# A change to a kernel

A Trainium2 kernel in raw Bass. Each change is traced through the code before it is run; then its result is given, and at the end why.

## The inputs

From the reference program:

~~~python
D_MODEL = 1024
BATCH = 1
SEQ = 256
DEPTH = 1
DEC_BATCH = 8
DEC_SEQ = 1
PAST_LEN = 2048
PAGE_SIZE = 128
D_MIX = D_MODEL
CONV_CH = D_MIX // 2
CONV_WIDTH = 31
GDN_HEADS = 4
GDN_DK = 128
GDN_DV = 128
GDN_QK = GDN_HEADS * GDN_DK
GDN_V = GDN_HEADS * GDN_DV
QKV_CH = 2 * GDN_QK + GDN_V
SHORT_CONV = 4
GDN_CHUNK = 64
N_MEM = 256
X_HEADS = 4
X_HEAD_DIM = D_MODEL // X_HEADS
N_EXPERTS = 32
TOP_K = 4
D_EXPERT = D_MODEL
SWIGLU_LIMIT = 7.0
SWIGLU_ALPHA = 1.702
NORM_EPS = 1e-6
OFF_QKV = 2 * CONV_CH
OFF_Z = OFF_QKV + QKV_CH
OFF_A = OFF_Z + GDN_V
OFF_B = OFF_A + GDN_HEADS
P_IN = OFF_B + GDN_HEADS
kernel_name = 'hymba_conformer_gdn_moe_step'
~~~

The reference program's inputs, by name, type and shape:

~~~text
x_prompt: float32 [1, 256, 1024]
mem_prompt: float32 [1, 256, 1024]
x_sample: float32 [8, 1, 1024]
state_conformer_conv: float32 [1, 8, 30, 512]
state_gdn_conv: float32 [1, 8, 3, 1536]
state_gdn: float32 [1, 8, 4, 128, 128]
cache_mem_k: float32 [1, 8, 256, 4, 256]
cache_mem_v: float32 [1, 8, 256, 4, 256]
w_in: float32 [1, 1024, 3080]
b_glu: float32 [1, 1024]
w_dw: float32 [1, 31, 512]
b_dw: float32 [1, 512]
ln_g: float32 [1, 512]
ln_b: float32 [1, 512]
w_sc: float32 [1, 4, 1536]
a_log: float32 [1, 4]
dt_bias: float32 [1, 4]
g_onorm: float32 [1, 128]
w_out: float32 [1, 1024, 1024]
g_mix: float32 [1, 1024]
g_xattn: float32 [1, 1024]
g_mem: float32 [1, 1024]
w_xq: float32 [1, 1024, 1024]
w_mk: float32 [1, 1024, 1024]
w_mv: float32 [1, 1024, 1024]
w_xo: float32 [1, 1024, 1024]
g_moe: float32 [1, 1024]
w_router: float32 [1, 1024, 32]
b_router: float32 [1, 32]
w_gu: float32 [1, 32, 1024, 2048]
b_gu: float32 [1, 32, 2048]
w_dn: float32 [1, 32, 1024, 1024]
b_dn: float32 [1, 32, 1024]
g_final: float32 [1024]
~~~

## The kernel

This version passes the check below. Parts that the changes do not touch are left out, as marked.

~~~python
import math
from contextlib import ExitStack
import concourse.bass as bass
from concourse import mybir
ALU = mybir.AluOpType
ACT = mybir.ActivationFunctionType
AX = mybir.AxisListType
F32 = mybir.dt.float32
I32 = mybir.dt.int32
U32 = mybir.dt.uint32
P = 128
def pre_moe_jobs(levels, sample_groups):
# ... lines 13 to 47 left out
    jobs += [("s_attn", 1), ("attn", 6), ("attn", 7), ("s_attn_t",)]
    jobs += [("xo", d) for d in range(8)]
    jobs += [("logits",), ("moe_norm",), ("logits_t",), ("h_tok", 0), ("h_tok", 1)] + [("h_tok", i) for i in range(2, 6)]
    jobs += [("position",)]
    return jobs
def bass_hymba_step(nc, a, outs):
# ... lines 54 to 57 left out
    TP = x_prompt.shape[1]
    TS = x_sample.shape[0]
    T = TP + TS
    D = x_prompt.shape[2]
    KT = D // P
    NT = TP // P
    H = st_gdn.shape[2]
    BH = TS * H
    E = w_gu.shape[1]
# ... lines 67 to 76 left out
    SLOTS = 64
    RANKED = SLOTS - x_sample.shape[0]
# ... lines 79 to 82 left out
    NG = BH // GROUP
    ROWS = [(0, 0, P), (1, P, P), (2, TP, TS)]
    with ExitStack() as ctx:
        def sb(name, shape, dt=F32):
            t = ctx.enter_context(nc.sbuf_tensor(name, shape, dt))
            return t[tuple(slice(None) for _ in shape)]
        sems = {}
        def sem(name):
            if name not in sems:
                sems[name] = ctx.enter_context(nc.semaphore(name))
            return sems[name]
# ... lines 94 to 112 left out
        def wait_filled(eng, *key):
            eng.wait_ge(sem(f"filled{job(key) % 8}"), uses(key))
        def wait_drained(eng, *key):
            eng.wait_ge(sem(f"drained{job(key) % 8}"), uses(key))
        ring = sb("ring", [P, 12, 2048])
        region_m = sb("region_m", [P, 8192])
        region_p = sb("region_p", [P, 10560])
        scratch = ring[:, 8:12, :].rearrange("p s n -> p (s n)")
        def carve(base, at, n, dims=None, **sizes):
            v = base[:, at:at + n]
            return v.rearrange(dims, **sizes) if dims else v
        ident = sb("ident", [P, P])
        tri = sb("tri", [P, P])
# ... lines 126 to 144 stand in the diff
        x_tok = carve(region_m, 0, 3 * D, "p (t d) -> p t d", t=3)
        x_sq = carve(region_m, 3 * D, 3 * D, "p (t d) -> p t d", t=3)
        u_raw = carve(region_p, 0, QF * (HS + T), "p (f t) -> p f t", f=QF)
        qkv = carve(region_p, 3204, QF * T, "p (f t) -> p f t", f=QF)
        rows = carve(region_p, 3204, 2 * P, "p (a n) -> p a n", a=2)
        glu = carve(region_p, 6372, CF * (HC + T), "p (f t) -> p f t", f=CF)
        conv = carve(region_p, 7548, CF * T, "p (f t) -> p f t", f=CF)
        zg = carve(region_p, 8604, H * T, "p (f t) -> p f t", f=H)
        masks = carve(region_p, 9660, LEVELS * P, "p (l n) -> p l n", l=LEVELS)
        short_rows = scratch[0:TS * HS, 0:QF * P]
        short_hist = carve(scratch, 1536, QF * TS * HS, "p (f b j) -> p f b j", f=QF, b=TS)
        mix_sq = mix
# ... lines 157 to 164 left out
        s_state = [carve(base, 0, BH * P // 2, "p (c n) -> p c n", c=BH // 2) for base in (region_p, scratch)]
# ... lines 166 to 169 left out
        memT = carve(region_m, 0, KT * NMEM, "p (c t) -> p c t", c=KT)
        mkT = carve(region_m, 2048, KT * NMEM, "p (c t) -> p c t", c=KT)
        mem_tok = carve(region_p, 3204, 2 * D, "p (t d) -> p t d", t=2)
        mk_tok = carve(region_m, 4096, 2 * D, "p (t d) -> p t d", t=2)
        mv_tok = carve(region_m, 6144, 2 * D, "p (t d) -> p t d", t=2)
        qT = carve(region_p, 0, KT * T, "p (c t) -> p c t", c=KT)
        oT = carve(region_p, 2112, KT * T, "p (c t) -> p c t", c=KT)
        probs = carve(region_p, 4224, 2048, "p (t h m) -> p t h m", t=NT, h=XH)
        pT = carve(region_p, 6272, 2048, "p (h u t) -> p h u t", h=XH, u=2)
        q_bc = carve(region_p, 6272, 4096, "p (s n) -> p s n", s=4)
# ... lines 180 to 186 stand in the diff
        qk_s = rn[:, 1, P:P + 64].rearrange("p (m f j) -> p m f j", m=2, f=2 * H)
        v_s = rn[:, 1, P + 64:P + 64 + BH]
        s_prod = [carve(region_p, 2112 + 512 * m, 512) for m in range(2)]
        v_blocks = carve(region_p, 5252, 8 * P, "p (r n) -> p r n", r=8)
        s_pr = mix[0:BH, 0, 0:NMEM]
        q_s = mix[0:TS, 2:6, :].rearrange("p a b -> p (a b)")[:, 0:D]
        s_attn_rows = mix[:, 2:4, :].rearrange("p a b -> p (a b)")[:, 0:512]
        s_pT = mix[:, 6:8, :].rearrange("p a b -> p (a b)")[:, 0:2 * TS * BH].rearrange("p (m b c) -> p m b c", m=2, b=TS)
        x2_sq = carve(region_p, 2112, KT * T)
        x3_sq = carve(region_p, 0, KT * T)
        g_bc = mix.rearrange("p a b -> p (a b)")[:, 0:D]
        final = [banks[:, 1024:2048], banks[:, 3072:4096]]
        final_s = banks[:, 0:256]
        g_s = mix.rearrange("p a b -> p (a b)")[:, D:D + 256]
        xs_pad = rn.rearrange("p a b -> p (a b)")[:, 0:256].rearrange("p (d b) -> p d b", d=KT)
        ys = sig.rearrange("p a b -> p (a b)")[:, 0:256]
        sq_s = sig.rearrange("p a b -> p (a b)")[:, 256:512]
        sq_p = hT.rearrange("p a b -> p (a b)")
        h_tok = carve(region_p, 0, 3 * D, "p (t d) -> p t d", t=3)
        y_out = carve(region_p, 0, 3 * D, "p (t d) -> p t d", t=3)
# ... lines 207 to 216 left out
        sel = carve(region_p, 4000, 3 * SLOTS, "p (t s) -> p t s", t=3)
        gsel = carve(region_p, 4192, 3 * P, "p (t s) -> p t s", t=3)
        scat = carve(region_p, 4576, T)
        one_hot = carve(region_p, 4840, SLOTS)
# ... lines 221 to 227 left out
        act_t = carve(region_p, 8488, 512, "p (c m) -> p c m", c=4)
        bias_sb = carve(region_p, 9000, D)
        n_quads_i = sb("n_quads_i", [P, 1], I32)
        last_quad_i = sb("last_quad_i", [P, 1], I32)
        last_item_i = sb("last_item_i", [P, 1], I32)
        q_scratch = nc.dram_tensor("q_scratch", (TS, D), F32, kind="Internal").ap()
        PR = {}
        at = 0
        for name, n in (("mix", 8), ("xattn", 8), ("mem", 8), ("moe", 8), ("b_glu", 8),
# ... lines 237 to 241 left out
        def pcol(name, i):
            return par[:, 0, PR[name] + i:PR[name] + i + 1]
        def dw(tap, f):
            return par[:, 1, tap * CF + f:tap * CF + f + 1]
# ... lines 246 to 283 left out
        LAST = [("qkv", 3), ("qkv", 7), ("qkv", 11), ("z", 3), ("glu_b", 3), ("glu_a", 3), ("mk", 1), ("mk", 3),
                ("mv", 1), ("w_out", 3), ("w_out", 7), ("xq", 3), ("xq", 7), ("mv", 3), ("xo", 3), ("xo", 7)]
        def wslot(g):
            return ring[:, 2 * (g % 4):2 * (g % 4) + 2, :].rearrange("p s n -> p (s n)").rearrange(
                "p (k n) -> p k n", k=KT)
        block = ctx.enter_context(nc.Block())
        PIECES = 6
        NSLOT = 8
        UNROLL = 4
        def piece_src(e, s):
# ... lines 294 to 313 stand in the diff
        def _(sp):
            sp.dma_start(x_tok[:, 0, :], x_prompt[0, 0:P, :]).then_inc(sem("x0_in"), 16)
            sp.dma_start(x_tok[0:TS, 2, :], x_sample[:, 0, :]).then_inc(sem("xs_in"), 16)
            for k, s in ((0, "group0a"), (4, "group0")):
                sp.dma_start(wslot(0)[:, k:k + 4, :], w_in[0, k * P:(k + 4) * P, GROUPS[0][2]:GROUPS[0][2] + 512].rearrange(
                    "(k p) n -> p k n", p=P)).then_inc(sem(s), 16)
            sp.dma_start(wab[:, :, 0:2 * H], w_in[0, :, 3072:3080].rearrange("(k p) n -> p k n", p=P)).then_inc(
                sem("wab_in"), 16)
            sp.dma_start(short_rows, st_short[0].rearrange("b j c -> (b j) c")).then_inc(sem("short_in"), 16)
            sp.dma_start(dtb, dt_bias[0:1, :].to_broadcast([P, H])).then_inc(sem("ab_par"), 16)
            sp.dma_start(alog, a_log[0:1, :].to_broadcast([P, H])).then_inc(sem("ab_par"), 16)
            def load_kv(i):
# ... lines 326 to 339 left out
                src = (cache_k if i < TS else cache_v)[0, i % TS].rearrange("(t p) h d -> p t (h d)", p=P)
                sp.dma_start(kv[i % NKV], src).then_inc(sem(f"kv{i % NKV}"), 16)
            def param(row0, n, src):
                sp.dma_start(rows[row0:row0 + n, 0, :], src).then_inc(sem("param_in"), 16)
            for g, (_, w, c0) in enumerate(GROUPS):
# ... lines 345 to 360 left out
                    sp.dma_start(s_state[0], half[0]).then_inc(sem("s_state_in"), 16)
                    for c in range(NT):
                        wait_drained(sp, "qk", c)
                    sp.dma_start(s_state[1], half[1]).then_inc(sem("s_state_in"), 16)
                    wait_drained(sp, "k_tok", 1)
                    sp.dma_start(mem_tok, mem_prompt[0].rearrange("(t p) d -> p t d", p=P)).then_inc(sem("mem_in"), 16)
                if g >= 4:
                    wait_filled(sp, *LAST[g - 4])
                if g:
# ... lines 370 to 376 stand in the diff
                    wait_filled(sp, "s_attn", 1)
                elif n == 6:
                    for d in range(8):
# ... lines 380 to 405 stand in the diff
                sp.dma_start(g_s[32 * j:32 * (j + 1), :], src).then_inc(sem("g_bc_in"), 16)
            for t, r0, m in ROWS[0:NT]:
                sp.wait_ge(sem("y_rows_out"), t + 1)
                sp.dma_start(y_prompt[0, r0:r0 + P, :], y_out[:, t, :]).then_inc(sem("y_stored"), 16)
            sp.wait_ge(sem("ys_out"), 1)
            store_sample(sp, 3)
            sp.wait_ge(sem("y_stored"), 16 * (NT + 4))
        @block.gpsimd
        def _(pool):
# ... lines 415 to 424 left out
            pool.iota(iota[:, :], [[0, 2], [1, SLOTS]], 1, 0, allow_small_or_imprecise_dtypes=True).then_inc(
                sem("const0"), 1)
            pool.wait_ge(sem("const0"), 1)
            pool.memset(iota[:, :].rearrange("p (u s) -> p u s", u=2)[:, :, RANKED:SLOTS], -1e6)
# ... lines 429 to 454 left out
            pool.iota(iota_s, [[0, 2], [1, SLOTS]], 1, 0, allow_small_or_imprecise_dtypes=True).then_inc(
# ... lines 456 to 482 left out
            for b in range(TS):
                if b >= 4:
                    pool.wait_ge(sem("k_used"), b - 3)
                pool.dma_start(q_bc[:, b % 4, :], q_scratch[b:b + 1, :].to_broadcast([P, D])).then_inc(
# ... lines 487 to 493 left out
            pool.dma_start(bias_sb[0:E, :], b_gu[0, :, 0:D]).then_inc(sem("biases_in"), 16)
            pool.dma_start(bias_sb[E:2 * E, :], b_gu[0, :, D:2 * D]).then_inc(sem("biases_in"), 16)
# ... lines 496 to 498 left out
        def _(pe):
            def project(key, g, f, src, width, ready=None):
# ... lines 501 to 506 left out
                for k in range(KT):
# ... lines 508 to 511 left out
                    m = pe.matmul(ps(key)[:, 0:width], w[:, k, f * P:(f + 1) * P], src[:, k, 0:width],
                                  start=(k == 0), stop=(k == KT - 1))
# ... lines 514 to 528 left out
            def narrow(key, w, ready):
                open_bank(pe, key)
                for k in range(KT):
                    ready(k)
                    j = k % 4
                    m = pe.matmul(ps(key)[j * E:(j + 1) * E, 0:T], w[:, k, :], hT[:, k, :], start=(k < 4),
                                  stop=(k >= 4))
                filled(m, key)
            def fold_rows(key, src, n):
                open_bank(pe, key)
                wait_drained(pe, src)
                pe.wait_ge(sem("fold"), 1)
                for t, r0, m in ROWS:
                    ins = pe.matmul(ps(key)[0:m, n * t:n * t + n], folded[:, r0:r0 + m], fold[:, 0:n], start=True,
                                    stop=True)
                filled(ins, key)
            BUSY = {("x_t", 0): (4, 4), ("x_t", 2): (1, 1), ("x_t", 4): (1, 1), ("x_t", 6): (1, 1), ("x_root",): (3, 1),
                    ("qkv", 0): (4, 1), ("s_attn_t",): (1, 4), ("xo", 0): (3, 4)}
# ... lines 547 to 551 left out
            for key in sorted(JOB, key=JOB.get):
# ... lines 553 to 597 left out
                elif kind == "qkv":
                    project(key, key[1] // 4, key[1] % 4, hT, T, lambda k: pe.wait_ge(sem("h_mix"), k + 1))
                elif kind == "z":
                    project(key, 3, key[1], hT, T)
                elif kind == "glu_b":
                    project(key, 4, key[1], hT, T)
                elif kind == "glu_a":
                    project(key, 5, key[1], hT, T)
# ... lines 606 to 614 left out
                elif kind in ("decay_row", "beta_row"):
                    c = key[1]
                    src = (inv_x if kind == "decay_row" else inv_t)[c]
                    open_bank(pe, key)
                    pe.wait_ge(sem(kind), c + 1)
                    filled(pe.matmul(ps(key)[:, :], ones[:, :], src.rearrange("p h n -> p (h n)"), start=True,
# ... lines 621 to 716 left out
                elif kind == "s_decay":
                    open_bank(pe, key)
                    pe.wait_ge(sem("s_rhs"), 1)
                    filled(pe.matmul(ps(key)[:, 0:2 * BH], ones[0:TS, :], s_rhs[0:TS, :], start=True, stop=True), key)
                elif kind == "s_kq":
                    open_bank(pe, key)
                    pe.wait_ge(sem("s_kq"), 1)
                    filled(pe.matmul(ps(key)[:, 0:BH], ones[:, :], s_kq[:, :], start=True, stop=True), key)
                elif kind in ("s_krow", "s_vrow"):
                    open_bank(pe, key)
                    pe.wait_ge(sem("k_pad" if kind == "s_krow" else "v_pad"), 1)
                    src = k_pad if kind == "s_krow" else v_pad
                    filled(pe.transpose(ps(key)[:, 0:P], src.rearrange("p j r -> p (j r)"), ident[:, :]), key)
# ... lines 730 to 740 left out
                elif kind == "s_rd":
                    open_bank(pe, key)
                    pe.wait_ge(sem("pick"), 1)
                    rd = ps(key)[:, 0:2 * BH].rearrange("p (b h k) -> p b h k", b=TS, h=H)
# ... lines 745 to 766 left out
                elif kind in ("mk", "mv"):
# ... lines 768 to 771 left out
                    for k in range(KT):
                        wait_drained(pe, "mem_t", k)
                        ins = pe.matmul(ps(key)[:, :], memT[:, k, t * P:(t + 1) * P], wslot(g)[:, k, :],
                                        start=(k == 0), stop=(k == KT - 1))
# ... lines 776 to 786 left out
                elif kind == "o_norm":
# ... lines 788 to 790 left out
                    filled(pe.matmul(ps(key)[:, 0:T], ones[:, :], mix[:, h, :], start=True, stop=True), key)
# ... lines 792 to 822 left out
                elif kind == "w_out":
# ... lines 824 to 826 left out
                    project(key, 9 + key[1] // 4, key[1] % 4, mix, T)
                elif kind == "x_norm":
                    token_sums(key, x2_sq, "x2_sum", 4)
                elif kind == "xq":
                    project(key, 11 + key[1] // 4, key[1] % 4, hT, T)
                elif kind == "q_s":
# ... lines 833 to 835 left out
                    for k in range(KT):
                        pe.wait_ge(sem("h_xattn"), k + 1)
                        for h in range(XH):
                            c0 = (h % 2) * XD
                            ins = pe.matmul(ps(key)[32 * h:32 * h + TS, 0:XD], hT[:, k, TP:T],
                                            wslot(11 + h // 2)[:, k, c0:c0 + XD], start=(k == 0), stop=(k == KT - 1))
# ... lines 842 to 875 left out
                elif kind == "s_score_t":
                    open_bank(pe, key)
                    pe.wait_ge(sem("k_used"), TS)
                    for m in range(2):
                        ins = pe.transpose(ps(key)[0:BH, m * P:(m + 1) * P], s_sc[:, m, :], ident[:, :])
                    filled(ins, key)
                elif kind == "s_prob_t":
                    open_bank(pe, key)
                    pe.wait_ge(sem("s_probs"), 1)
                    for m in range(2):
                        ins = pe.transpose(ps(key)[:, m * BH:(m + 1) * BH], s_pr[:, m * P:(m + 1) * P],
                                           ident[0:BH, 0:BH])
                    filled(ins, key)
                elif kind == "s_attn":
                    open_bank(pe, key)
                    wait_drained(pe, "s_prob_t")
                    for b in range(4 * key[1], 4 * key[1] + 4):
                        i = TS + b
                        pe.wait_ge(sem(f"kv{i % NKV}"), 16 * (i // NKV + 1))
                        for m in range(2):
                            for n in range(2):
                                j = 2 * m + n
                                ins = pe.matmul(ps(key)[j * BH:(j + 1) * BH, :], s_pT[:, m, b, :],
# ... lines 899 to 903 left out
                elif kind == "s_attn_t":
# ... lines 905 to 910 left out
                elif kind == "xo":
                    if key[1] == 0:
                        for d in range(8):
                            wait_drained(pe, "attn", d)
                        wait_drained(pe, "s_attn_t")
# ... lines 916 to 918 left out
                elif kind == "logits":
                    pe.wait_ge(sem("wr_in"), 32)
                    narrow(key, wr, lambda k: pe.wait_ge(sem("h_moe"), k + 1))
                elif kind == "logits_t":
                    fold_rows(key, "logits", E)
                elif kind == "h_tok":
# ... lines 925 to 927 left out
                    for u in range(4):
                        ins = pe.transpose(ps(key)[0:m, u * P:(u + 1) * P], hT[:, 4 * hf + u, r0:r0 + m], ident[:, :])
# ... lines 930 to 943 left out
            def halves(n, lhs, rhs0, rhs1, start, stop):
                for u, rhs in ((0, rhs0), (1, rhs1)):
                    ins = pe.matmul(bank[n][u * SLOTS:(u + 1) * SLOTS, :], lhs, rhs, start=start, stop=stop)
                return ins
            def gather(i, last):
                pe.wait_ge(sem("sel_ready"), i + 1)
                pe.wait_ge(sem("hg_rows_ready"), i + 1)
                for t, r0, m in ROWS[0:last + 1]:
                    ins = halves(2, sel[0:m, t, :], h_tok[0:m, t, 0:512], h_tok[0:m, t, 512:1024], t == 0, t == last)
# ... lines 953 to 966 left out
            def add_bias(n, r, start):
                for u in range(2):
                    pe.matmul(bank[n][u * SLOTS:(u + 1) * SLOTS, :], one_hot[r * E:(r + 1) * E, :],
                                    bias_sb[r * E:(r + 1) * E, u * 512:(u + 1) * 512], start=start, stop=False)
            def scatter(i, part):
# ... lines 972 to 974 left out
                for n in range(4 * part, 4 * part + 4):
# ... lines 976 to 980 left out
                        pe.wait_ge(sem("scat_added"), 8 * i + (n - 2))
                    pe.matmul(bank[SCATTER_BANKS[n % 4]][:, 0:T], y_rows[u * SLOTS:(u + 1) * SLOTS, c * P:(c + 1) * P],
                              scat[u * SLOTS:(u + 1) * SLOTS, :], start=True, stop=True).then_inc(
                        sem("scattered"), 1)
            gather(0, 2)
            stay_busy(bank[4], 3, 1)
            turn_gathered(0)
            stay_busy(bank[4], 3, 1)
            pe.wait_ge(sem("biases_in"), 16 * 3)
            def place_free(i):
# ... lines 991 to 1003 stand in the diff
                ins.then_inc(sem("piece_used"), 1)
            def biases(i):
                pe.wait_ge(sem("one_hot"), i + 1)
                pe.wait_ge(sem("y_ready"), i + 1)
                add_bias(5, 2, True)
                add_bias(0, 0, False)
                add_bias(1, 1, False)
# ... lines 1011 to 1023 stand in the diff
                i = UNROLL * q + u
                place_free(i)
                for s in range(3):
                    weights(q, u, first, s)
                turn_gates(i)
                biases(i)
                weights(q, u, first, 3)
                gather(i + 1, 1)
                scatter(i, 0)
                turn_gathered(i + 1)
                pe.wait_ge(sem("act_ready"), i + 1)
# ... lines 1035 to 1045 stand in the diff
                item(last_quad, u, False)
            u = UNROLL - 1
            last = last_quad * UNROLL + u
            def residual_rows(t, hf):
                _, r0, m = ROWS[t]
                for k in range(4):
# ... lines 1052 to 1058 stand in the diff
                              start=(c == 0), stop=False)
            def scatter_rows(t, stop, c0=0, c1=512):
                _, r0, m = ROWS[t]
                for hf in range(2):
                    ins = pe.matmul(final[t][:, hf * 512 + c0:hf * 512 + c1],
                                    scat[hf * SLOTS:(hf + 1) * SLOTS, r0:r0 + P],
                                    y_rows[hf * SLOTS:(hf + 1) * SLOTS, c0:c1], start=False, stop=stop)
                if stop:
                    ins.then_inc(sem("final_rows"), 1)
            def scatter_sample(stop):
                for j in range(4):
                    hf, c = divmod(j, 2)
                    ins = pe.matmul(final_s[32 * j:32 * j + TS, :], scat[hf * SLOTS:(hf + 1) * SLOTS, TP:T],
                                    y_rows[hf * SLOTS:(hf + 1) * SLOTS, c * 256:(c + 1) * 256], start=False, stop=stop)
# ... lines 1073 to 1075 left out
            weights(last_quad, u, False, 0)
            weights(last_quad, u, False, 1)
            for hf in range(2):
                residual_rows(0, hf)
            weights(last_quad, u, False, 2)
            turn_gates(last, 4)
            biases(last)
            weights(last_quad, u, False, 3)
# ... lines 1084 to 1094 left out
            second_weights(last_quad, u, False, (4,))
            turn_gates(last + 1, 4)
            second_weights(last_quad, u, False, (5,))
# ... lines 1098 to 1110 left out
        def _(act):
            def load(dst, src, s):
                act.dma_start(dst, src).then_inc(sem(s), 16)
            load(x_tok[:, 1, :], x_prompt[0, P:2 * P, :], "x1_in")
            load(rows[PR["mix"]:PR["mix"] + 8, 0, :], g_mix[0].rearrange("(c p) -> c p", p=P), "gmix_in")
# ... lines 1116 to 1122 left out
            def inv_root(key, width, scale):
                wait_filled(act, *key)
                link(act.activation(rn[:, 1, 0:width], ps(key)[:, 0:width], ACT.Ln, bias=eps_t[:, 0:1], scale=scale))
                drained(act.activation(rn[:, 0, 0:width], rn[:, 1, 0:width], ACT.Exp, scale=-0.5), key)
                wait_drained(act, *key)
            def gain_and_square(kind, d, gain, sq, h_sem, sq_sem):
                wait_drained(act, kind, d)
                act.mul(hT[:, d, :], xT[:, d, :], pcol(gain, d)).then_inc(sem(h_sem), 1)
                act.activation(sq[:, d * T:(d + 1) * T], xT[:, d, :], ACT.Square).then_inc(sem(sq_sem), 1)
            def token_roots(key, n, dst, s, bias):
                wait_filled(act, *key)
                link(act.activation(dst[0:n, :], ps(key)[0:n, 0:6:2], ACT.Ln, bias=eps_t[0:n, 0:1], scale=1.0 / D))
# ... lines 1135 to 1142 left out
            link(act.activation(x_rs, x_ss, ACT.Ln, bias=eps_t[:, 0:1], scale=1.0 / D))
# ... lines 1144 to 1149 left out
            load(wr, w_router[0].rearrange("(k p) n -> p k n", p=P), "wr_in")
            load(br_bc, b_router[0:1, :].to_broadcast([P, E]), "wr_in")
# ... lines 1152 to 1212 left out
            def glu_gate(i):
# ... lines 1214 to 1216 left out
                drained(act.activation(sig[:, i % 2, :], ps(("glu_b", i))[:, 0:T], ACT.Sigmoid,
                                       bias=pcol("b_glu", CF + i)), ("glu_b", i))
            order = sorted(JOB, key=JOB.get)
            for key in order[JOB[("inv_t", 0, 0)]:JOB[("mk", 0)]]:
# ... lines 1221 to 1234 left out
                elif key[0] == "s_decay":
                    ln_exp_table()
                    wait_filled(act, "s_decay")
                    act.activation(s_eg, ps(("s_decay",))[:, 0:BH], ACT.Exp)
                    drained(act.copy(s_beta, ps(("s_decay",))[:, BH:2 * BH]), ("s_decay",))
# ... lines 1240 to 1258 left out
            link(act.activation(m_rs, m_ss, ACT.Ln, bias=eps_t[:, 0:1], scale=1.0 / D))
# ... lines 1260 to 1266 left out
            for h in range(H):
                wait_drained(act, "o_t", 1)
                act.activation(mix[:, h, :], mix[:, H + h, :], ACT.Square).then_inc(sem("o_sq"), 1)
            for h in range(H):
                wait_filled(act, "o_norm", h)
                drained(act.activation(mix[:, h, :], ps(("o_norm", h))[:, 0:T], ACT.Ln, bias=eps_t[:, 0:1],
# ... lines 1273 to 1275 left out
            act.activation(mix[:, 0:H, :], mix[:, 0:H, :], ACT.Exp, scale=-0.5).then_inc(sem("o_inv_root"), 1)
# ... lines 1277 to 1292 left out
            for f in range(CF):
                act.activation(mix[:, f, :], conv[:, f, :], ACT.Silu, scale=pcol("ln_g", f),
# ... lines 1295 to 1321 left out
            act.activation(s_pr, ps(("s_score_t",))[0:BH, 0:NMEM], ACT.Exp, bias=smx[0:BH, 0:1],
                           accum_out=smx[0:BH, 1:2]).then_inc(sem("s_exp"), 1)
# ... lines 1324 to 1335 left out
            drained(act.copy(folded, ps(("logits",))[:, 0:T]), ("logits",))
            wait_filled(act, "moe_norm")
            link(act.activation(x3_rs[:, 0:2], ps(("moe_norm",))[:, 0:4:2], ACT.Ln, bias=eps_t[:, 0:1], scale=1.0 / D))
            link(act.activation(x3_rs[0:TS, 2:3], ps(("moe_norm",))[0:TS, 4:5], ACT.Ln, bias=eps_t[0:TS, 0:1],
                                scale=1.0 / D))
# ... lines 1341 to 1361 left out
            def gathered_columns(i, n):
                act.wait_ge(sem("hg_t"), i + 1)
                act.copy(hg.rearrange("p c (u s) -> p (c u) s", u=2)[:, :, 0:n],
                         bank[3][:, :].rearrange("p (c s) -> p c s", s=SLOTS)[:, :, 0:n]).then_inc(sem("hg_ready"), 1)
            act.preload_act_table(ACT.Sigmoid)
            gathered_rows(0)
            gathered_columns(0, SLOTS)
# ... lines 1369 to 1373 left out
            def act_columns(i, n):
                act.wait_ge(sem("act_turned"), i + 1)
                act.copy(act_t.rearrange("p c m -> p (c m)"), bank[n][:, :]).then_inc(sem("act_t_ready"), 1)
            with act.Fori(0, last) as i:
# ... lines 1378 to 1382 left out
                act.wait_ge(sem("piece_used"), PIECES * i + PIECES)
# ... lines 1384 to 1389 left out
            act.wait_ge(sem("piece_used"), PIECES * last + PIECES)
# ... lines 1391 to 1393 left out
            def final_root(src, t):
                link(act.activation(f_rs[:, t:t + 1], src, ACT.Ln, bias=eps_t[:, 0:1], scale=1.0 / D))
                act.activation(f_rs[:, t:t + 1], f_rs[:, t:t + 1], ACT.Exp, scale=-0.5).then_inc(sem("f_rs"), 1)
            for t in range(NT):
                act.wait_ge(sem("final_rows"), 1 + 2 * t)
                link(act.activation(sq_p[:, t * D:(t + 1) * D], final[t], ACT.Square, accum_out=f_ss[:, t:t + 1]))
                final_root(f_ss[:, t:t + 1], t)
                if t == 0:
                    act.wait_ge(sem("final_rows"), 2)
# ... lines 1403 to 1409 stand in the diff
            for j in range(3):
                store_sample(act, j)
        @block.vector
        def _(dve):
            chain = [0]
            def link(ins):
                chain[0] += 1
                ins.then_inc(sem("dve_step"), 1)
                dve.wait_ge(sem("dve_step"), chain[0])
            def add_squares(sq, k, s):
                dve.wait_ge(sem(f"{s}_sq"), k + 1)
                ins = dve.tensor_tensor(sq[:, 0:T], sq[:, 0:T], sq[:, k * T:(k + 1) * T], ALU.add)
                if k < KT - 1:
# ... lines 1423 to 1435 left out
            dve.memset(rn[:, 0, 0:2 * P], 0.0).then_inc(sem("pad_zero"), 1)
            wait_filled(dve, "gmix")
            drained(dve.tensor_copy(par[:, 0, 0:8], ps(("gmix",))[:, 0:8]), ("gmix",))
# ... lines 1439 to 1442 left out
            def param(i):
                n0, n = (8, PAR_ROWS) if i == 0 else (0, DW_ROWS)
                wait_filled(dve, "param", i)
                drained(dve.tensor_copy(par[:, i, n0:n], ps(("param", i))[:, n0:n]), ("param", i))
            wait_filled(dve, "x_root")
            for c in range(8):
                wait_drained(dve, "x_t", c)
                ins = dve.scalar_tensor_tensor(out=hT[:, c, :], in0=xT[:, c, :], scalar=pcol("mix", c),
# ... lines 1451 to 1463 left out
            def decay_inputs():
                wait_filled(dve, "ab")
                drained(dve.tensor_copy(folded, ps(("ab",))[:, 0:T]), ("ab",))
# ... lines 1467 to 1473 left out
            def conv_short(f):
                wait_drained(dve, "qkv", f)
                for j in range(SC):
                    w = pcol("w_sc", j * QF + f)
                    src = u_raw[:, f, j:j + TP]
                    if j == 0:
                        link(dve.tensor_scalar(qkv[:, f, 0:TP], src, w, None, ALU.mult))
# ... lines 1481 to 1487 left out
                    if j:
                        ins = dve.scalar_tensor_tensor(out=qkv[:, f, 0:TP], in0=src, scalar=w, in1=qkv[:, f, 0:TP],
# ... lines 1490 to 1517 left out
            for j, v in enumerate((g_log, beta)):
                ins = dve.tensor_tensor(s_rhs[0:TS, j * BH:(j + 1) * BH].rearrange("p (b h) -> p b h", b=TS),
# ... lines 1520 to 1571 left out
            def conv_some(n):
                for f, j in conv_steps[:n]:
                    dve.wait_ge(sem("dve_step"), conv_mark[f])
                    src = glu[:, f, j:j + TP]
                    sample = conv[:, f, TP:T]
                    if j == 0:
                        wait_drained(dve, "glu_a", f)
                        ins = dve.tensor_scalar(conv[:, f, 0:TP], src, dw(0, f), pcol("b_dw", f), ALU.mult, ALU.add)
                    elif j < TAPS:
                        ins = dve.scalar_tensor_tensor(out=conv[:, f, 0:TP], in0=src, scalar=dw(j, f),
                                                       in1=conv[:, f, 0:TP], op0=ALU.mult, op1=ALU.add)
                    elif j == TAPS:
                        wait_drained(dve, "conv_hist", f // 2)
                        w = par[:, 1, 0:DW_ROWS].rearrange("p (j f) -> p f j", f=CF)[:, f, 0:HC]
# ... lines 1586 to 1601 left out
            for key in order[JOB[("inv_t", 0, 0)]:JOB[("w_neg",)]]:
# ... lines 1603 to 1643 left out
                elif key[0] == "s_kq":
                    wait_filled(dve, "s_kq")
                    drained(dve.tensor_copy(s_kq[:, :], ps(("s_kq",))[:, 0:BH]), ("s_kq",))
                elif key[0] == "glu_a":
# ... lines 1648 to 1650 left out
                    drained(dve.scalar_tensor_tensor(out=glu[:, i, HC:HC + T], in0=ps(key)[:, 0:T],
                                                     scalar=pcol("b_glu", i), in1=sig[:, i % 2, :], op0=ALU.add,
# ... lines 1653 to 1656 left out
            rd = ps(("s_rd",))[:, 0:2 * BH].rearrange("p (c j) -> p c j", j=2)
# ... lines 1658 to 1667 left out
            drained(dve.tensor_tensor(mix[:, H:2 * H, TP:T], s_o.rearrange("p (b h) -> p h b", b=TS),
                                      s_kq.rearrange("p (b h) -> p h b", b=TS), ALU.add), ("s_rd",))
            conv_some(5)
            def o_rows(c):
                wait_filled(dve, "o_t", c)
                drained(dve.tensor_copy(mix[:, H:2 * H, c * P:(c + 1) * P], by_head(("o_t", c))), ("o_t", c))
# ... lines 1674 to 1701 left out
            dve.scalar_tensor_tensor(out=mix[:, H:2 * H, :], in0=mix[:, H:2 * H, :], scalar=pcol("onorm", 0),
                                     in1=mix[:, 0:H, :], op0=ALU.mult, op1=ALU.mult).then_inc(sem("o_scaled"), 1)
# ... lines 1704 to 1710 left out
            dve.tensor_tensor(conv, conv, rn[:, 0, :].unsqueeze(1).to_broadcast([P, CF, T]), ALU.mult).then_inc(
                sem("ln_scaled"), 1)
            dve.wait_ge(sem("z_silu"), 1)
            dve.tensor_tensor(mix[:, H:2 * H, :], mix[:, H:2 * H, :], zg, ALU.mult).then_inc(sem("mix_gdn"), 1)
# ... lines 1715 to 1723 left out
            for b in range(TS):
                dve.wait_ge(sem(f"kv{b % NKV}"), 16 * (b // NKV + 1))
                dve.wait_ge(sem(f"q_bc{b % 4}"), 16 * (b // 4 + 1))
                for m in range(2):
                    for h in range(XH):
                        kb = kv[b % NKV][:, m, h * XD:(h + 1) * XD]
                        ins = dve.tensor_tensor_reduce(kb, kb, q_bc[:, b % 4, h * XD:(h + 1) * XD], 1.0, 0.0,
                                                       ALU.mult, ALU.add, s_sc[:, m, b * XH + h:b * XH + h + 1])
# ... lines 1732 to 1750 left out
            link(dve.tensor_reduce(smx[0:BH, 0:1], ps(("s_score_t",))[0:BH, 0:NMEM], AX.X, ALU.max))
            dve.tensor_scalar(smx[0:BH, 0:1], smx[0:BH, 0:1], -1.0, None, ALU.mult).then_inc(
                sem("s_neg_max"), 1)
            dve.wait_ge(sem("s_exp"), 1)
            drained(dve.reciprocal(smx[0:BH, 2:3], smx[0:BH, 1:2]), ("s_score_t",))
            wait_drained(dve, "s_score_t")
            dve.tensor_scalar(s_pr, s_pr, smx[0:BH, 2:3], None, ALU.mult).then_inc(sem("s_probs"), 1)
            wait_filled(dve, "s_prob_t")
            dve.wait_ge(sem("s_pT_zero"), 1)
            for m in range(2):
                for b in range(TS):
                    c = m * BH + b * XH
# ... lines 1763 to 1774 left out
            wait_filled(dve, "s_attn_t")
            v = ps(("s_attn_t",))[:, :].rearrange("p (e u m q b h) -> p e u m q b h", e=2, u=2, m=2, q=2, b=TS)
            for q in range(2):
                for e in range(2):
                    h = 2 * q + e
                    ins = dve.tensor_reduce(oT[:, 2 * h:2 * h + 2, TP:T], v[:, e, :, :, q, :, h].rearrange(
                        "p u m b -> p u b m"), AX.X, ALU.add)
            drained(ins, ("s_attn_t",))
            dve.memset(y_rows, 0.0).then_inc(sem("y_ready"), 1)
            dve.memset(hg_rows, 0.0).then_inc(sem("hg_rows_ready"), 1)
# ... lines 1785 to 1791 stand in the diff
                    add_squares(x3_sq, d - 1, "x3")
            add_squares(x3_sq, 7, "x3")
            dve.memset(lg, 0.0)
            link(dve.memset(sel[:, 2, :], 0.0))
            link(dve.tensor_copy(sel[0:TS, 2, RANKED:SLOTS], ident[0:TS, 0:TS]))
            link(dve.memset(key8, -1e38))
            link(dve.memset(lg[:, :, E:E + 4], -1e38))
            wait_filled(dve, "logits_t")
            wait_drained(dve, "moe_norm")
            for t, _, m in ROWS:
                ins = dve.scalar_tensor_tensor(out=lg[0:m, t, 0:E], in0=ps(("logits_t",))[0:m, t * E:(t + 1) * E],
                                               scalar=x3_rs[0:m, t:t + 1], in1=br_bc[0:m, :], op0=ALU.mult,
                                               op1=ALU.add)
            drained(ins, ("logits_t",))
            wait_drained(dve, "logits_t")
# ... lines 1807 to 1831 left out
            def select(e, i):
                for t in range(2):
                    ins = dve.tensor_scalar(sel[:, t, :], iota[:, 0:SLOTS], posm[:, t, bass.ds(e, 1)], None,
# ... lines 1835 to 1846 left out
                        sem("scat_added"), 1)
            def expert_column(e):
                dve.tensor_copy(one_hot, fold[:, bass.ds(e, 1)].to_broadcast([P, SLOTS])).then_inc(sem("one_hot"), 1)
# ... lines 1850 to 1858 left out
            dve.tensor_scalar(n_quads_i[:, :], cmax[:, 4:5], float(E // UNROLL), None, ALU.mult).then_inc(
                sem("routed"), 1)
            for dst, n in ((last_quad_i, E // UNROLL), (last_item_i, E)):
                dve.tensor_scalar(dst[:, :], cmax[:, 4:5], float(n), -1.0, ALU.mult, ALU.add).then_inc(
                    sem("routed"), 1)
            def activate(i):
                dve.wait_ge(sem("piece_used"), PIECES * i + 4)
# ... lines 1866 to 1877 left out
            with dve.Fori(0, last) as i:
                prev = (i + (E - 1)) % E
                nxt = (i + 1) % E
                select_gates(prev, i)
                dve.wait_ge(sem("gsel_ready"), i + 1)
                dve.tensor_scalar(posm[:, :, bass.ds(prev, 1)], posm[:, :, bass.ds(prev, 1)], -float(RANKED), None,
                                  ALU.add).then_inc(sem("pos_moved"), 1)
                dve.wait_ge(sem("pos_moved"), i + 1)
                dve.wait_ge(sem("gathered"), i + 1)
                select(nxt, i + 1)
# ... lines 1888 to 1893 stand in the diff
            activate(last)
            select_gates(E - 1, last + 1)
            dve.wait_ge(sem("g_bc_in"), 80)
            for t in range(NT):
                dve.wait_ge(sem("f_rs"), t + 1)
                dve.scalar_tensor_tensor(out=y_out[:, t, :], in0=final[t], scalar=f_rs[:, t:t + 1], in1=g_bc,
                                         op0=ALU.mult, op1=ALU.mult).then_inc(sem("y_rows_out"), 1)
                if t == 0:
                    dve.wait_ge(sem("sq_s"), 1)
                    dve.tensor_tensor(ys, final_s, g_s, ALU.mult).then_inc(sem("xs_pad"), 1)
_INS = ["x_prompt", "mem_prompt", "x_sample", "state_conformer_conv", "state_gdn_conv", "state_gdn", "cache_mem_k",
        "cache_mem_v", "w_in", "b_glu", "w_dw", "b_dw", "ln_g", "ln_b", "w_sc", "a_log", "dt_bias", "g_onorm",
        "w_out", "g_mix", "g_xattn", "g_mem", "w_xq", "w_mk", "w_mv", "w_xo", "g_moe", "w_router", "b_router",
        "w_gu", "b_gu", "w_dn", "b_dn", "g_final"]
_OUTS = [(1, 256, 1024), (8, 1, 1024), (1, 1, 30, 512), (1, 1, 3, 1536), (1, 1, 4, 128, 128), (1, 1, 256, 4, 256),
         (1, 1, 256, 4, 256), (1, 8, 30, 512), (1, 8, 3, 1536), (1, 8, 4, 128, 128)]
def kernel(**inputs):
    import numpy as _np
# ... lines 1912 to 1918 stand in the diff
        arrays[f"in_{name}"] = v
        args.append(nc.dram_tensor(f"in_{name}", v.shape, _mybir.dt.from_np(v.dtype), kind="ExternalInput").ap())
    outs = [nc.dram_tensor(f"out_{i}", s, _mybir.dt.float32, kind="ExternalOutput").ap()
            for i, s in enumerate(_OUTS)]
    bass_hymba_step(nc, args, outs)
    r = _run(nc, [arrays], core_ids=[0])
    return tuple(r.results[0][f"out_{i}"] for i in range(len(_OUTS)))
~~~

## The check

Each version is built for the chip and then run in the instruction-level simulator with its race detector on. The run must end, and the outputs must be finite and agree with the reference within bounds. A version can fail by a data race, a semaphore race, a deadlock, NaN or inf, wrong values, a read of memory that it has not written, or a refusal by the build. The simulator fills memory that was never written with NaN and refuses most reads of bytes that still belong to an earlier tile.

## Change 1, to the kernel above

~~~diff
--- before.py
+++ after.py
@@ -126,19 +126,20 @@
         tri_strict = sb("tri_strict", [P, P])
         ones = sb("ones", [P, P])
         iota = sb("iota", [P, 2 * SLOTS])
-        par = sb("par", [P, 2, P])
+        late = sb("late", [P, 4096])
+        par = carve(late, 0, 2 * P, "p (a n) -> p a n", a=2)
         xT = sb("xT", [P, KT, T])
         hT = sb("hT", [P, KT, T])
         mix = sb("mix", [P, KT, T])
-        rn = sb("rn", [P, 2, T])
-        folded = sb("folded", [P, T])
+        rn = carve(late, 256, 2 * T, "p (a t) -> p a t", a=2)
+        folded = carve(late, 784, T)
         fold = sb("fold", [P, E])
-        sig = sb("sig", [P, 2, T])
+        sig = carve(late, 1048, 2 * T, "p (a t) -> p a t", a=2)
         wab = sb("wab", [P, KT, E])
         iota_s = wab.rearrange("p k n -> p (k n)")[:, 0:2 * SLOTS]
         own_slot = wab.rearrange("p k n -> p (k n)")[:, 2 * SLOTS:2 * SLOTS + E]
-        wr = sb("wr", [P, KT, E])
-        br_bc = sb("br_bc", [P, E])
+        wr = carve(late, 1576, KT * E, "p (k n) -> p k n", k=KT)
+        br_bc = carve(late, 1832, E)
         small = sb("small", [P, 512])
         eps_t = sb("eps_t", [P, 4])
         inv_len = carve(region_m, 0, 2 * H * T, "p (f t) -> p f t", f=2 * H)
@@ -180,7 +181,7 @@
         kv = [v.rearrange("p (t d) -> p t d", t=2)
               for v in [ring[:, 8 + i, :] for i in range(4)] + [region_m[:, 4096:6144]]]
         NKV = len(kv)
-        s_sc = sb("s_sc", [P, 2, BH])
+        s_sc = carve(late, 1864, 2 * BH, "p (m n) -> p m n", m=2)
         k_pad = rn[:, 0, 0:P].rearrange("p (j r) -> p j r", j=4)
         v_pad = rn[:, 0, P:2 * P].rearrange("p (j r) -> p j r", j=4)
         k_row = rn[:, 1, 0:P]
@@ -294,20 +295,26 @@
             if s < 4:
                 return w_gu[0, e, 2 * s * P:2 * (s + 1) * P, :].rearrange("(p v) n -> p (v n)", v=2)
             return w_dn[0, e, 4 * (s - 4) * P:4 * (s - 3) * P, :].rearrange("(p v) n -> p (v n)", v=4)
-        EXTRA = NSLOT
-        extra = [v.rearrange("p a b -> p (a b)")[:, 0:2 * D] for v in (hT, mix)]
-        def slot_of(n, first):
-            return n if first and n <= EXTRA else (n - 1) % NSLOT
+        WIDE = 4 * (NSLOT + 2)
+        FIRST_QUADS = 2
+        extra = [[v.rearrange("p a b -> p (a b)")[:, 0:2 * D] for v in (hT, mix)],
+                 [late[:, 0:2 * D], late[:, 2 * D:4 * D]]]
+        def slot_of(n):
+            return n % (NSLOT + 2) if n < WIDE else (n - WIDE) % NSLOT
+        def loads(n):
+            return n // (NSLOT + 2) + 1 if n < WIDE else WIDE // (NSLOT + 2) + (n - WIDE) // NSLOT + 1
         def piece_slot(j):
             if j < 6:
                 return ring[:, 2 * j:2 * j + 2, :].rearrange("p s n -> p (s n)")
             return region_m[:, 4096 * (j - 6):4096 * (j - 5)]
-        def gu_rows(j, v):
-            return extra[v] if j == EXTRA else piece_slot(j)[:, 2 * v * D:2 * (v + 1) * D]
+        def piece_cols(j, a, b):
+            if j < NSLOT:
+                return piece_slot(j)[:, a:b]
+            return extra[j - NSLOT][a // (2 * D)][:, a % (2 * D):a % (2 * D) + b - a]
         def landed(q, n):
-            return 48 * q + 16 * ((n - 1) // NSLOT + 1)
+            return 48 * q + 16 * (n // NSLOT)
         def landed_first(n):
-            return 32 if n == EXTRA else 16 if n < EXTRA else 16 * ((n - 1) // NSLOT + 1)
+            return (32 if slot_of(n) >= NSLOT else 16) * loads(n)
         def store_sample(eng, j):
             eng.dma_start(y_sample[:, 0, 256 * j:256 * (j + 1)], ys[32 * j:32 * j + TS, :]).then_inc(sem("y_stored"), 16)
         @block.sync
@@ -370,7 +377,19 @@
                     sp.dma_start(wslot(g), cols(w, c0)).then_inc(sem(f"group{g % 4}"), 16)
             for i in range(NKV, 2 * TS):
                 load_kv(i)
-            for n in (0, 1, 4, 5, 6, 7, 2, 3):
+            def fetch(n):
+                j = slot_of(n)
+                src = piece_src(n // PIECES, n % PIECES)
+                if j < NSLOT:
+                    sp.dma_start(piece_slot(j), src).then_inc(sem(f"piece{j}"), 16)
+                else:
+                    for h in range(2):
+                        fetch_half(n, h)
+            def fetch_half(n, h):
+                j = slot_of(n)
+                src = piece_src(n // PIECES, n % PIECES)
+                sp.dma_start(extra[j - NSLOT][h], src[:, 2 * h * D:2 * (h + 1) * D]).then_inc(sem(f"piece{j}"), 16)
+            for n in (0, 1, 4, 5, 6, 7):
                 if n < 4:
                     wait_filled(sp, *LAST[12 + n])
                 elif n == 4:
@@ -380,26 +399,29 @@
                         wait_filled(sp, "attn", d)
                     sp.wait_ge(sem("mk_out"), 16)
                     sp.wait_ge(sem("mv_out"), 16)
-                sp.dma_start(piece_slot(n), piece_src(n // PIECES, n % PIECES)).then_inc(sem(f"piece{n}"), 16)
+                fetch(n)
+            wait_filled(sp, "s_attn_t")
+            fetch_half(8, 1)
+            for n in (2, 3):
+                wait_filled(sp, *LAST[12 + n])
+                fetch(n)
+            wait_drained(sp, "logits_t")
+            fetch(9)
             for i in range(6):
                 wait_filled(sp, "h_tok", i)
-            wait_filled(sp, "s_attn_t")
-            src = piece_src(EXTRA // PIECES, EXTRA % PIECES)
-            for v in range(2):
-                sp.dma_start(extra[v], src[:, 2 * v * D:2 * (v + 1) * D]).then_inc(sem(f"piece{EXTRA}"), 16)
-            for n in range(EXTRA + 1, PIECES * UNROLL):
-                j = slot_of(n, True)
-                sp.wait_ge(sem("piece_used"), n - NSLOT if n <= 2 * NSLOT else n - NSLOT + 1)
-                sp.dma_start(piece_slot(j), piece_src(n // PIECES, n % PIECES)).then_inc(sem(f"piece{j}"), 16)
+            fetch_half(8, 0)
+            for n in range(NSLOT + 2, FIRST_QUADS * PIECES * UNROLL):
+                sp.wait_ge(sem("piece_used"), n - NSLOT - 1)
+                fetch(n)
             sp.wait_ge(sem("routed"), 3)
             nq = sp.value_load(n_quads_i[0:1, 0:1], min_val=E // UNROLL, max_val=5 * E // UNROLL)
-            with sp.Fori(1, nq) as q:
+            with sp.Fori(FIRST_QUADS, nq) as q:
                 e0 = (q * UNROLL) % E
                 for n in range(PIECES * UNROLL):
-                    j = slot_of(n, False)
                     sp.wait_ge(sem("piece_used"), PIECES * UNROLL * q + (n - NSLOT + 1))
-                    sp.dma_start(piece_slot(j), piece_src(e0 + n // PIECES, n % PIECES)).then_inc(sem(f"piece{j}"), 16)
-            sp.wait_ge(sem("piece_used"), EXTRA + 1)
+                    sp.dma_start(piece_slot(n % NSLOT), piece_src(e0 + n // PIECES, n % PIECES)).then_inc(
+                        sem(f"piece{n % NSLOT}"), 16)
+            sp.wait_ge(sem("piece_used"), WIDE)
             sp.dma_start(g_bc, g_final.rearrange("(o n) -> o n", o=1).to_broadcast([P, D])).then_inc(sem("g_bc_in"), 16)
             for j in range(4):
                 src = g_final[256 * j:256 * (j + 1)].rearrange("(o n) -> o n", o=1).to_broadcast([32, 256])
@@ -991,13 +1013,21 @@
                 pe.wait_ge(sem("gu_read"), i + 1)
                 pe.wait_ge(sem("scat_added"), 8 * i + 1)
                 pe.wait_ge(sem("hg_ready"), i + 2)
+            def wait_piece(q, u, first, s):
+                n = PIECES * u + s
+                if first:
+                    n += PIECES * UNROLL * q
+                    j = slot_of(n)
+                    pe.wait_ge(sem(f"piece{j}"), landed_first(n))
+                else:
+                    j = n % NSLOT
+                    pe.wait_ge(sem(f"piece{j}"), landed(q, n))
+                return j
             def weights(q, u, first, s):
-                n = PIECES * u + s
-                j = slot_of(n, first)
-                pe.wait_ge(sem(f"piece{j}"), landed_first(n) if first else landed(q, n))
+                j = wait_piece(q, u, first, s)
                 for v in range(2):
                     x_k = hg[:, 2 * (s % 2) + v, (s // 2) * SLOTS:(s // 2 + 1) * SLOTS]
-                    w = gu_rows(j, v)
+                    w = piece_cols(j, 2 * v * D, 2 * (v + 1) * D)
                     for g in range(2):
                         ins = halves(g, x_k, w[:, g * D:g * D + 512], w[:, g * D + 512:(g + 1) * D],
                                      s == 0 and v == 0, s == 3 and v == 1)
@@ -1011,13 +1041,10 @@
             def second_weights(q, u, first, pieces=(4, 5)):
                 pe.wait_ge(sem("act_t_ready"), UNROLL * q + u + 1)
                 for s in pieces:
-                    n = PIECES * u + s
-                    j = slot_of(n, first)
-                    pe.wait_ge(sem(f"piece{j}"), landed_first(n) if first else landed(q, n))
-                    w = piece_slot(j)
+                    j = wait_piece(q, u, first, s)
                     for v in range(4):
-                        ins = halves(5, act_t[:, v, (s - 4) * SLOTS:(s - 3) * SLOTS],
-                                     w[:, v * D:v * D + 512], w[:, v * D + 512:(v + 1) * D],
+                        w = piece_cols(j, v * D, (v + 1) * D)
+                        ins = halves(5, act_t[:, v, (s - 4) * SLOTS:(s - 3) * SLOTS], w[:, 0:512], w[:, 512:D],
                                      False, s == 5 and v == 3)
                     ins.then_inc(sem("piece_used"), 1)
             def item(q, u, first):
@@ -1035,11 +1062,12 @@
                 turn(act_rows, 4, "act_turned")
                 scatter(i, 1)
                 second_weights(q, u, first)
-            for u in range(UNROLL):
-                item(0, u, True)
+            for q in range(FIRST_QUADS):
+                for u in range(UNROLL):
+                    item(q, u, True)
             pe.wait_ge(sem("routed"), 3)
             last_quad = pe.value_load(last_quad_i[0:1, 0:1], min_val=E // UNROLL - 1, max_val=5 * E // UNROLL - 1)
-            with pe.Fori(1, last_quad) as q:
+            with pe.Fori(FIRST_QUADS, last_quad) as q:
                 for u in range(UNROLL):
                     item(q, u, False)
             for u in range(UNROLL - 1):
@@ -1052,7 +1080,7 @@
                     pe.matmul(final[t][:, hf * 512 + k * P:hf * 512 + (k + 1) * P], xT[:, 4 * hf + k, r0:r0 + P],
                               ident[:, :], start=(k == 0), stop=False)
             def residual_sample():
-                pe.wait_ge(sem("xs_pad"), 1)
+                pe.wait_ge(sem("xs_pad"), 2)
                 for d in range(KT):
                     j, c = divmod(d, 2)
                     pe.matmul(final_s[32 * j:32 * (j + 1), c * P:(c + 1) * P], xs_pad[:, d, :], ident[:, :],
@@ -1403,7 +1431,7 @@
                     act.activation(sq_s, final_s, ACT.Square, accum_out=f_ss[:, 2:3]).then_inc(sem("sq_s"), 1)
             act.wait_ge(sem("fold_s"), 1)
             final_root(bank[4][:, 0:1], 2)
-            act.wait_ge(sem("xs_pad"), 2)
+            act.wait_ge(sem("xs_pad"), 3)
             act.wait_ge(sem("f_rs"), 3)
             act.mul(ys, ys, f_rs[:, 2:3]).then_inc(sem("ys_out"), 1)
             act.wait_ge(sem("ys_out"), 1)
@@ -1785,7 +1813,6 @@
             dve.memset(hg, 0.0).then_inc(sem("hg_ready"), 1)
             dve.memset(xl, 0.0).then_inc(sem("gu_read"), 1)
             dve.memset(act_t, 0.0).then_inc(sem("scat_added"), 1)
-            dve.memset(xs_pad, 0.0)
             for d in range(8):
                 add_to_x("xo", d)
                 if d >= 2:
@@ -1888,6 +1915,7 @@
                 activate(i)
                 expert_column(nxt)
                 add_rows(i)
+            dve.memset(xs_pad[:, :, TS:], 0.0).then_inc(sem("xs_pad"), 1)
             dve.wait_ge(sem("scat_added"), 8 * last + 1)
             dve.tensor_copy(xs_pad[:, :, 0:TS], xT[:, :, TP:T]).then_inc(sem("xs_pad"), 1)
             select_gates(E - 2, last)
@@ -1912,7 +1940,7 @@
     import concourse.bacc as _bacc
     from concourse import mybir as _mybir
     from concourse.bass_utils import run_bass_kernel_spmd as _run
-    nc = _bacc.Bacc("TRN2", target_bir_lowering=False, num_devices=1)
+    nc = _bacc.Bacc("TRN2", target_bir_lowering=False, num_devices=1, dynamic_dma_scratch_size=8192)
     arrays, args = {}, []
     for name in _INS:
         v = _np.ascontiguousarray(inputs[name])
~~~

### Trace

1. The diff, hunk by hunk.
- `late = sb("late", [P, 4096])` replaces seven allocations. par is 0..255, rn 256..783, folded 784..1047, sig 1048..1575, wr 1576..1831, br_bc 1832..1863, s_sc 1864..1927.
- The slot maps change: slots 0..7 stay in ring and region_m, slot 8 is hT plus mix, and slot 9 is both halves of `late`. Semaphore piece9 is new.
- On sync, `fetch` and `fetch_half` are added, the prefetch order changes, two quads are unrolled, and the final wait becomes WIDE.
- On PE, `wait_piece` and `piece_cols` are added, two quads use first=True, and the xs_pad wait goes from 1 to 2.
- On ACT, the xs_pad wait goes from 2 to 3.
- On DVE, the xs_pad memset moves after the loop and covers only columns TS onward, with an increment.
- In the build, `dynamic_dma_scratch_size=8192` is set.

2. Space. Bytes per partition: ring 98304, region_m 32768, region_p 42240, late 16384, and xT, hT and mix 3 x 8448 = 25344. The sum is 215040. ident, tri, tri_strict and ones add 2048, iota 512, fold 128, wab 1024, small 2048, eps_t 16 and the three integer tiles 12, giving 220828.
The Trainium skill's SBUF page gives 224 KiB active less a 16 KiB descriptor scratch. If the argument halves that scratch, the limit is about 221,000, leaving about 200 bytes. The previous sum is 220828 - 16384 + 7712 = 212156 against about 212,800, with about 650 spare. Rounding small tiles to 32 bytes costs about 100 and still leaves about 100. Further allocations could only stand in left-out lines; most visible temporaries are carves. It fits on what is printed, narrowly.

3. Could the smaller scratch break a Pool DMA? The printed Pool DMAs are a [128, 1024] broadcast and 32-row bias loads, each a few hundred descriptors at most. The rest are left out. Nothing printed exceeds an 8 KiB ring.

4. Slot arithmetic. WIDE = 40. For n = 0..39 the slot is n % 10; for 40..47 it is 0..7. The wait before fetch n is `piece_used >= n - 9`. n=10 goes to slot 0, previously piece 0, free at 1, wait 1. n=29 goes to slot 9, previously 19, free at 20, wait 20. n=40 goes to slot 0, previously 30, free at 31, wait 31. n=47 goes to slot 7, previously 37, wait 38. All are exact.
In the loop, q=2, n=0 waits 48-7 = 41, and slot 0 held piece 40, free at 41. q=2, n=8 waits 49 and the occupant was piece 48. Exact too.

5. Landing counts. `loads(0)` is 1, `loads(39)` is 4, `loads(40)` through `loads(47)` are 5, so each of slots 0..7 stands at 80 after two quads. At q=2, n=0 `landed` gives 96, the sixth load; n=23 gives 96+32 = 128, the eighth; q=3, n=0 gives 144, the ninth. For slots 8 and 9 two halves of 16 make 32 per load, so piece 38 waits 128.
Can a later half fill an earlier count? The next load of slot 8 (piece 18) waits `piece_used` 9, which PE reaches only after its wait for 32. No mixing.

6. Do the columns map right? Slots 8 and 9 hold pieces with s = 2,0,4,2 and 3,1,5,3, so 28 and 29 are w_dn. For v=2, `piece_cols(j, 2048, 3072)` picks half 1 at 0..1023; v=3 picks 1024..2047. For gate weights v=1 picks all of half 1. The sources have 4096 columns and the halves cut at 2048. Consistent.

7. Is `late` dead when piece 9 is fetched? The gate is `wait_drained(sp, "logits_t")`. That increment comes from the last DVE instruction reading br_bc. Before it: PE's fold_rows read folded and filled logits_t; narrow read wr before logits filled. ACT's gain_and_square read of par precedes h_moe, which PE waits on for every k. DVE's own accesses to sig, rn and s_sc lie earlier in its queue; PE's s_score_t read of s_sc was awaited by DVE. The wr and br_bc DMAs precede `wr_in` 32. Lines 1807 to 1831 and 1341 to 1361 are left out, so a later reader there cannot be checked; no printed one exists.

8. Is mix free for `fetch_half(8, 1)`? It waits for s_attn_t filled, so the transposes of s_attn_rows are done. s_pT was read by s_attn, s_pr by s_prob_t, both earlier on PE. q_s left by way of q_scratch, whose broadcasts fed the k_used waits before s_score_t. w_out's reads are earlier still. The next printed use is g_bc. hT half 0 still follows `wait_filled(sp, "h_tok", i)` for all six, and the h_tok transposes are the last printed readers of hT.

9. Does sync's new order stall? s_attn_t is a job before xo, and pieces 2 and 3 wait for xo 3 and xo 7. Then logits_t drains, then h_tok. PE reaches each without any piece, since pieces are first needed after gather(0). PE's second quad runs before `routed`; sync's unrolled fetches also precede its `routed` wait. No cycle.

10. Does the late memset of xs_pad hit live weights? xs_pad is late 256..511, last holding piece 39. DVE's loop runs to at least i=30, where `activate` waits 6*30+4 = 184, well over 40. Slot 9 is not loaded again. Memset writes columns 8..31 and the copy writes 0..7: disjoint, covering all 32 read by PE.

11. The xs_pad count: memset 1, copy 2, ys product 3, all from DVE's queue. `residual_sample` waits 2, ACT waits 3; ys waits also on sq_s. No older printed wait remains. The removed memset carried no increment, so no count elsewhere shifts. ys and sq_s in sig, and sq_p in hT, come only after the final rows.

12. g_bc into mix waits 40; the last piece in mix is 38, used at 39. Closed. `last_quad_i` is at least 7, so starting both loops at 2 agrees; the tail uses `landed(last_quad, n)`, correct by step 5.

13. Weighing. Slot counts, landing values and semaphore shifts agree. The riskiest new access is sync's write of piece 9 over par, rn, folded, sig, wr, br_bc and s_sc; `wait_drained(sp, "logits_t")` closes it for every printed reader. Residual doubts are the narrow space and unseen readers. The forecast is a pass.

Verdict before the run: it passes the check (chance of passing: 80 in 100).

### Result

The version passed the check. It also gave the right result on a Trainium2 chip.

## Why change 1 passed

A near version failed with a data race:

~~~text
RaceCondition: Single-core race (core 0)
WRITE(late) without proper synchronization with prior op WRITE(late) which is DVE instruction #1247, but this WRITE is only synchronized with DVE instructions through #1246.
Prior Instruction I-5946 : DVE Memset out=[dt.float32@late_set+256:[[4096, 128], [1, 256]]] mode=Const constant=0 
Current Instruction I-5952 : DVE TensorCopy wait:S[scat_added]>=R[DVE_tmp_5949] out=[dt.float32@late_set+256:[[4096, 128], [32, 8], [1, 8]]] in=[dt.float32@xT_set+256:[[2112, 128], [264, 8], [1, 8]]]  update:S[xs_pad]++1
~~~

From that version to this one:

~~~diff
--- before.py
+++ after.py
@@ -1081,5 +1081,5 @@
                               ident[:, :], start=(k == 0), stop=False)
             def residual_sample():
-                pe.wait_ge(sem("xs_pad"), 1)
+                pe.wait_ge(sem("xs_pad"), 2)
                 for d in range(KT):
                     j, c = divmod(d, 2)
@@ -1432,5 +1432,5 @@
             act.wait_ge(sem("fold_s"), 1)
             final_root(bank[4][:, 0:1], 2)
-            act.wait_ge(sem("xs_pad"), 2)
+            act.wait_ge(sem("xs_pad"), 3)
             act.wait_ge(sem("f_rs"), 3)
             act.mul(ys, ys, f_rs[:, 2:3]).then_inc(sem("ys_out"), 1)
@@ -1916,5 +1916,5 @@
                 expert_column(nxt)
                 add_rows(i)
-            dve.memset(xs_pad, 0.0)
+            dve.memset(xs_pad[:, :, TS:], 0.0).then_inc(sem("xs_pad"), 1)
             dve.wait_ge(sem("scat_added"), 8 * last + 1)
             dve.tensor_copy(xs_pad[:, :, 0:TS], xT[:, :, TP:T]).then_inc(sem("xs_pad"), 1)
~~~

The likeliest place to break is the reuse of xs_pad. It is a view of rn, now floats 256..511 of late, where piece 39 sits. The zeroing therefore moved behind the DVE loop, close to the copy into the same tile. `dve.memset(xs_pad[:, :, TS:], 0.0).then_inc(sem("xs_pad"), 1)` writes columns 8..31 of each group of 32 and the copy writes 0..7, so the two writes share no byte. PE needs both, and `pe.wait_ge(sem("xs_pad"), 2)` waits for both increments; the ys product makes the third, so ACT waits 3.

The near version zeroed all 256 floats with no increment. Its message names I-5946, the Memset over `[1, 256]`, and I-5952, the TensorCopy over `[[32, 8], [1, 8]]`: 64 floats per partition written twice. The copy was synchronized with DVE only through #1246, and the memset is #1247. The wait between them, on `scat_added`, does not cover the memset. The rule, that two overlapping writes on the DVE queue need synchronization between them, comes from the message. The Trainium skill's VectorE page says the DRAIN is not a visibility fence, but measures reads after writes.

In the kernel before the change the memset stood far earlier, with later `link(...)` calls waiting on DVE between it and the copy.

The fetch over late is held by `wait_drained(sp, "logits_t")`.

The trace in hindsight. The forecast was right. Steps 10 and 11 decided it: they set the memset's columns 8..31 against the copy's 0..7, which is what the near version lacked, and counted the semaphore to 2 for PE and 3 for ACT. Recounted and found to hold: 220828 bytes, the waits 41 and 49, the landings 80, 96, 128 and 144, and 184 against 40. Step 3 rested on an estimate of descriptors and on left-out Pool DMAs, step 2 on an assumed meaning of the scratch argument and on left-out allocations, and step 7 on lines 1807 to 1831 and 1341 to 1361. The build and run settle the space and those readers for this check; the right result on the chip supports the 8192 scratch for that run.

To carry over. When a memset moves next to another write of the same tile on the Vector engine, check that the two write disjoint elements or that a wait that covers the first one's completion, or an explicit drain, stands between, and that every consumer's count includes the new increment.
